# A change to a kernel

A Trainium2 kernel in Tile. Each change is traced through the code before it is run; then its result is given, and at the end why.

## The inputs

From the reference program:

~~~python
D_MODEL = 1024
BATCH = 1
SEQ = 256
DEPTH = 2
GRID_W = 64
CTX_LEN = 256
HEAD_DIM = 64
A_HEADS = 6
A_KV_HEADS = 2
WINDOW = 128
B_HEADS = 4
NA_ROWS = 8
NA_COLS = 16
C_HEADS = 6
C_KV_HEADS = 2
MIX_WIDTH = (A_HEADS + B_HEADS + C_HEADS) * HEAD_DIM
Q_BLOCK = 128
ROPE_BASE = 10000.0
N_EXPERTS = 16
N_EXPERT_GROUPS = 4
TOP_K = 2
D_EXPERT = 512
EXPERT_BLOCK = 512
N_MOD = 6
LN_EPS = 1e-6
QK_EPS = 1e-6
NEG_INF = -1e30
DEEPNORM_ALPHA = (2 * DEPTH) ** 0.25
DEEPNORM_BETA = (8 * DEPTH) ** -0.25
PROJ_SIZES = (A_HEADS * HEAD_DIM, A_KV_HEADS * HEAD_DIM, A_KV_HEADS * HEAD_DIM,
              B_HEADS * HEAD_DIM, B_HEADS * HEAD_DIM, B_HEADS * HEAD_DIM,
              C_HEADS * HEAD_DIM, C_KV_HEADS * HEAD_DIM, C_KV_HEADS * HEAD_DIM)
PROJ_WIDTH = sum(PROJ_SIZES)
VALUE_SLOTS = (2, 5, 8)
kernel_name = 'hybrid_dit_parallel_heads_grouped_moe'
_drawn_inputs = setup_inputs
def setup_inputs(seed: int = 0) -> dict:
    key = jax.random.key(seed)
    ks = jax.random.split(key, 21)
    nrm = jax.random.normal
    f32 = jnp.float32
    col_scale = np.concatenate([np.full((s,), DEEPNORM_BETA if i in VALUE_SLOTS else 1.0, np.float32)
                                for i, s in enumerate(PROJ_SIZES)])
    return {
        'x': nrm(ks[0], (BATCH, SEQ, D_MODEL), f32),
        'c': nrm(ks[1], (BATCH, D_MODEL), f32),
        'ctx': nrm(ks[2], (BATCH, CTX_LEN, D_MODEL), f32),
        'c_ctx': nrm(ks[3], (D_MODEL,), f32),
        'w_in': nrm(ks[4], (DEPTH, D_MODEL, PROJ_WIDTH), f32) * (D_MODEL ** -0.5) * jnp.asarray(col_scale),
        'w_out': nrm(ks[5], (DEPTH, MIX_WIDTH, D_MODEL), f32) * (MIX_WIDTH ** -0.5 * DEEPNORM_BETA),
        'sink': 0.5 * nrm(ks[6], (DEPTH, A_HEADS), f32),
        'rpb': 0.1 * nrm(ks[7], (DEPTH, B_HEADS, 2 * NA_ROWS - 1, 2 * NA_COLS - 1), f32),
        'q_gain': 1.0 + 0.05 * nrm(ks[8], (DEPTH, HEAD_DIM), f32),
        'k_gain': 1.0 + 0.05 * nrm(ks[9], (DEPTH, HEAD_DIM), f32),
        'w_ada': nrm(ks[10], (DEPTH, D_MODEL, N_MOD * D_MODEL), f32) * (0.1 * D_MODEL ** -0.5),
        'b_ada': 0.01 * nrm(ks[11], (DEPTH, N_MOD * D_MODEL), f32),
        'ln1_g': 1.0 + 0.05 * nrm(ks[12], (DEPTH, D_MODEL), f32),
        'ln1_b': 0.01 * nrm(ks[13], (DEPTH, D_MODEL), f32),
        'ln2_g': 1.0 + 0.05 * nrm(ks[14], (DEPTH, D_MODEL), f32),
        'ln2_b': 0.01 * nrm(ks[15], (DEPTH, D_MODEL), f32),
        'w_router': nrm(ks[16], (D_MODEL, N_EXPERTS), f32) * (D_MODEL ** -0.5),
        'router_bias': 0.01 * nrm(ks[17], (N_EXPERTS,), f32),
        'w1': nrm(ks[18], (DEPTH, N_EXPERTS, D_MODEL, D_EXPERT), f32) * (D_MODEL ** -0.5),
        'w3': nrm(ks[19], (DEPTH, N_EXPERTS, D_MODEL, D_EXPERT), f32) * (D_MODEL ** -0.5),
        'w2': nrm(ks[20], (DEPTH, N_EXPERTS, D_EXPERT, D_MODEL), f32) * (D_EXPERT ** -0.5 * DEEPNORM_BETA),
    }
def setup_inputs(seed=0):
    import zlib
    import numpy as np
    out = dict(_drawn_inputs(seed))
    spreads = {}
    factors = {'sink': 38.277, 'rpb': 22.873, 'q_gain': 8.0, 'k_gain': 5.395}
    for name, (base, spread) in spreads.items():
        noise = np.random.default_rng([zlib.crc32(name.encode()), seed]).standard_normal(out[name].shape)
        drawn = base * np.exp(spread * noise) if base else spread * noise
        out[name] = jnp.asarray(drawn.astype(out[name].dtype))
    for name, factor in factors.items():
        out[name] = (out[name] * factor).astype(out[name].dtype)
    return out
~~~

## The kernel

This version passes the check below. Parts that the changes do not touch are left out, as marked.

~~~python
from contextlib import ExitStack
import numpy as np
import concourse.bass as bass
import concourse.tile as tile
from concourse import mybir
from concourse._compat import with_exitstack
F32 = mybir.dt.float32
F32R = mybir.dt.float32r
BF16 = mybir.dt.bfloat16
I32 = mybir.dt.int32
U32 = mybir.dt.uint32
AF = mybir.ActivationFunctionType
ALU = mybir.AluOpType
AX = mybir.AxisListType
PSUM = bass.MemoryType.PSUM
DRAM = bass.MemoryType.DRAM
P = 128
D = 1024
KT = 8
L = 2
NT_LAT = 2
GRID_W = 64
N_TOK = 512
HD = 64
NE = 16
DE = 512
CAP = (112, 64)
ALPHA = float((2 * L) ** 0.25)
EPS = 1e-6
# ... lines 30 to 38 stand in the diff
for _n, _w in (("ident", 128), ("bmask", 64), ("cosx", 128), ("sinx", 128), ("iota", 128), ("ebase0", 16), ("ebase1", 16), ("obase0", 16), ("obase1", 16),
               ("ig", 4), ("ie", 16), ("aux", 4), ("tri", 128), ("maskA", 256), ("ones", 128)):
    if _n == "tri":
        N_KEEP = _off
    CONSTS[_n] = (_off, _w)
# ... lines 44 to 79 left out
def layers(ctx: ExitStack, tc: tile.TileContext, x_in, x_ctx, c_in, w_in, w_out, w_ada, rows_in, lnv, sink, gains, rpbp,
           w_router, rbias, w1, w3, w2, consts, ln2c, out, dbg=None):
    nc = tc.nc
    V, S, G, T = nc.vector, nc.scalar, nc.gpsimd, nc.tensor
    def dump(name, ap):
        if dbg is not None and name in dbg:
            nc.sync.dma_start(dbg[name], ap)
    cpool = ctx.enter_context(tc.tile_pool(name="const", bufs=1))
    xpool = ctx.enter_context(tc.tile_pool(name="xs", bufs=1))
    ring = ctx.enter_context(tc.tile_pool(name="ring", bufs=RING_A))
    wsp = ctx.enter_context(tc.tile_pool(name="wsp", bufs=3))
    sm = ctx.enter_context(tc.tile_pool(name="sm", bufs=6))
# ... lines 92 to 101 left out
    cosx = cc("cosx").rearrange("p (t d) -> p t d", t=2)
    sinx = cc("sinx").rearrange("p (t d) -> p t d", t=2)
    cbf = cpool.tile([P, P + N_CONST - N_KEEP], BF16, name="cbf")
    G.tensor_copy(cbf[:, :P], ident)
    with tc.tile_pool(name="ctmp", bufs=1) as ctmp:
# ... lines 107 to 128 left out
    V.memset(epsc, EPS)
    csil = cpool.tile([P, KT, 32], F32, name="csil")
    V.memset(csil, 0.0)
    S.activation(out=csil[:, :, 0:2], in_=cT, func=AF.Silu)
    lncol = cpool.tile([P, 2, KT], F32, name="lncol")
    G.dma_start(lncol, ln2c)
    def unit(src, pool=ring, tag="w"):
        t = pool.tile([P, 2048], F32, tag=tag, name="w")
        nc.sync.dma_start(t, src)
        return t
    def split_w(w, n=1024):
        h = wsp.tile([P, n], F32R, tag="wh", name="wh")
        lo = wsp.tile([P, n], F32R, tag="wl", name="wl")
        S.copy(h, w)
        V.tensor_tensor(out=lo, in0=w, in1=h.bitcast(F32), op=ALU.subtract)
        return h, lo
    def mm3(out_, ah, al, bh, bl, start, stop):
        T.matmul(out_, ah, bh, start=start, stop=False)
# ... lines 147 to 163 stand in the diff
    def norm(r, dst):
        st = sm.tile([P, 2, 6], F32, tag="bnst", name="st")
        for j in range(2):
            V.bn_stats(out=st[:, j], in_=r[:, j * 512:(j + 1) * 512])
        mv = sm.tile([P, 2], F32, tag="bnmv", name="mv")
        V.bn_aggr(out=mv, in_=st)
        sd = sm.tile([P, 1], F32, tag="sd", name="sd")
        S.activation(out=sd, in_=mv[:, 1:2], func=AF.Sqrt, bias=epsc)
        ve = sm.tile([P, 1], F32, tag="ve", name="ve")
        V.tensor_scalar(out=ve, in0=mv[:, 1:2], scalar1=EPS, scalar2=None, op0=ALU.add)
        y = sm.tile([P, 1], F32, tag="ny", name="y")
        V.reciprocal(y, sd)
        a = sm.tile([P, 1], F32, tag="na", name="a")
        V.scalar_tensor_tensor(out=a, in0=y, scalar=y, in1=ve, op0=ALU.mult, op1=ALU.mult)
        V.tensor_scalar(out=a, in0=a, scalar1=-0.5, scalar2=1.5, op0=ALU.mult, op1=ALU.add)
        V.tensor_tensor(out=y, in0=y, in1=a, op=ALU.mult)
        V.tensor_scalar(out=dst, in0=r, scalar1=mv[:, 0:1], scalar2=y, op0=ALU.subtract, op1=ALU.mult)
    def bcast(bcp, src_row):
        t = bcp.tile([P, D], F32, tag="bc", name="bc")
# ... lines 183 to 185 left out
    def spread_bias(lh):
        S.dma_start(toep[lh].rearrange("q r k -> r q k"),
# ... lines 188 to 193 left out
    ucol = [[cpool.tile([P, 2, KT], F32, name=f"ucol{l}{v}") for v in range(2)] for l in range(L)]
    def row_vec(l, v):
        t = adar.tile([P, 256], F32, tag="vec", name="vec")
        G.dma_start(t, rows_in[l, v].rearrange("(g c) -> g c", g=4).unsqueeze(1).broadcast_to([4, 32, 256]))
        return t
    def ada(l, v, ps, tag):
        base = row_vec(l, v)
# ... lines 201 to 207 stand in the diff
                             w[:, k * 1024 + g * 256:k * 1024 + g * 256 + 256], start=(k == 0), stop=(k == 1))
            if u == 0 and v in (1, 2, 4, 5):
                V.scalar_tensor_tensor(out=row, in0=acc[:, 0:256], scalar=1.0, in1=base, op0=ALU.add,
# ... lines 211 to 218 stand in the diff
                          acc[:, 0:256].rearrange("p (j g c) -> p g j c", j=2, g=4)[:, :, :, 0:2])
        elif v == 2:
            G.dma_start(modd[l][0], row)
        elif v == 3:
            keep["sh2"] = row
        elif v == 4:
            g2 = adar.tile([P, 256], F32, tag="row2", name="g2")
            V.tensor_tensor(out=g2, in0=row, in1=row_vec(l, 6), op=ALU.mult)
            G.dma_start(modd[l][1], g2)
            b2 = adar.tile([P, 256], F32, tag="row2", name="b2")
            V.tensor_tensor(out=b2, in0=row, in1=row_vec(l, 7), op=ALU.mult)
            V.tensor_tensor(out=b2, in0=b2, in1=keep["sh2"], op=ALU.add)
            G.dma_start(modd[l][2], b2)
        else:
            G.dma_start(modd[l][3], row)
# ... lines 234 to 247 stand in the diff
        n_q = n_out * P
# ... lines 249 to 255 stand in the diff
                wk = sa.enter_context(tc.tile_pool(name="wk", bufs=2, side="right"))
                att = xs if not last else xs[:, 2:4]
                heads = {"A": 6, "B": 4, "C": 6}
                col0 = {"A": 0, "B": 384, "C": 640}
                banks = {f"{g}{b}": (g, b, 0, heads[g]) for g in "ABC" for b in range(2)}
                if not last:
                    for g in "AC":
                        banks[g + "2"], banks[g + "3"] = (g, 2, 0, 4), (g, 2, 4, 6)
                    banks["B2"] = ("B", 2, 0, 4)
                pend = []
                bias = [None]
                nev = [0]
                def evac(out_, in_):
                    nev[0] += 1
                    if nev[0] % 2:
                        S.copy(out_, in_)
                    else:
                        V.tensor_copy(out_, in_)
                class Bank:
                    def __init__(self, key):
                        self.grp, self.b, self.h0, self.h1 = banks[key]
                        self.nb = 1 if self.b < 2 else 2
                        self.nh = self.h1 - self.h0
                        self.o = None
                        self.nm = sm.tile([P, self.nb, self.nh], F32, tag="nm", name="nm", bufs=3)
                        self.z = sm.tile([P, self.nb, self.nh], F32, tag="z", name="z", bufs=3)
                def scores(ps, bk, h):
                    grp, b, nb = bk.grp, bk.b, bk.nb
                    qk, nq = qkt[grp], heads[grp]
                    kv = h if grp == "B" else h % 2
                    kh, kl = nq + kv, nq + (8 - nq) + kv // 2
                    r = slice(64 * (kv % 2), 64 * (kv % 2) + 64)
                    s = ps.tile([P, 512], F32, tag="s", name="s")
                    i = h - bk.h0
                    for c in range(nb):
                        q = slice((b + c) * P, (b + c + 1) * P)
                        k = slice(0, 512) if nb == 1 else slice(256, 512)
                        so = s if nb == 1 else s[:, c * 256:(c + 1) * 256]
                        T.matmul(so, qk[:, h, q], qk[:, kh, k], start=True, stop=False)
                        T.matmul(so, qk[r, h, q], qk[r, kl, k], start=False, stop=nb == 2 or grp != "A")
                    if nb == 1 and grp == "A":
                        o = 128 * (1 - b)
                        T.matmul(s[:, o:o + 128], identb, maskb[:, b], start=False, stop=True)
                    if nb == 1 and grp == "B":
                        V.tensor_tensor(out=s[:, 0:256], in0=s[:, 0:256], in1=bias[0][:, b, h], op=ALU.add)
                    mx = sm.tile([P, 2], F32, tag="mx", name="mx")
                    V.reduce_max(out=mx[:, :nb], in_=s.rearrange("p (b k) -> p b k", b=nb), axis=AX.X)
                    scale = HD ** -0.5
                    nm = bk.nm[:, :, i]
                    if grp == "A":
                        V.tensor_scalar(out=nm, in0=mx[:, :nb], scalar1=-scale, scalar2=nsink[:, l * 6 + h:l * 6 + h + 1],
                                        op0=ALU.mult, op1=ALU.min)
                    else:
                        V.tensor_scalar(out=nm, in0=mx[:, :nb], scalar1=-scale, scalar2=None, op0=ALU.mult)
                    p_ = wk.tile([P, 512], F32, tag="p", name="p", bufs=3)
                    w = 512 // nb
                    for c in range(nb):
                        S.activation(out=p_[:, c * w:(c + 1) * w], in_=s[:, c * w:(c + 1) * w], func=AF.Exp,
                                     scale=scale, bias=bk.nm[:, c, i:i + 1], accum_out=bk.z[:, c, i:i + 1])
                    return p_
                def values(ps, po, bk, h, p_):
# ... lines 317 to 319 left out
                    if bk.o is None:
                        bk.o = po.tile([P, 512], F32, tag="o", name="o")
                    tp = ps.tile([P, 512], F32, tag="s", name="ptp")
# ... lines 323 to 327 left out
                    for c in range(nb):
                        oc = (c * nh + i) * HD
                        for k in range(nk):
                            T.matmul(bk.o[:, oc:oc + HD], pt[:, (c * nk + k) * P:(c * nk + k + 1) * P],
                                     vt[:, (2 * (nb - 1)) + k, v0:v0 + HD], start=(k == 0), stop=(k == nk - 1))
                    if h < bk.h1 - 1:
                        return
                    if bk.grp == "A":
                        es = sm.tile([P, nb, nh], F32, tag="es", name="es", bufs=2)
                        V.tensor_tensor(out=es, in0=bk.nm, in1=sinkb[:, l * 6 + bk.h0:l * 6 + bk.h1][:, None, :].to_broadcast(
                            [P, nb, nh]), op=ALU.add)
                        S.activation(out=es, in_=es, func=AF.Exp)
                        V.tensor_tensor(out=bk.z, in0=bk.z, in1=es, op=ALU.add)
                    rz = sm.tile([P, nb, nh], F32, tag="rz", name="rz", bufs=2)
                    V.reciprocal(rz, bk.z)
                    c0 = col0[bk.grp] + bk.h0 * HD
                    V.tensor_tensor(
                        out=att[:, bk.b:bk.b + nb, c0:c0 + nh * HD].rearrange("p c (h d) -> p c h d", d=HD),
                        in0=bk.o[:, :nb * nh * HD].rearrange("p (c h d) -> p c h d", c=nb, d=HD),
                        in1=rz.unsqueeze(3).to_broadcast([P, nb, nh, HD]), op=ALU.mult)
# ... lines 348 to 360 stand in the diff
                    ctab = sp.enter_context(tc.tile_pool(name="ctab", bufs=1, side="right")).tile(
                        [P, 2, 4, HD], F32, name="ctab")
                    wp = sp.enter_context(tc.tile_pool(name="wp", bufs=2, side="right"))
                    pp = sp.enter_context(tc.tile_pool(name="pp", bufs=4, space=PSUM))
# ... lines 365 to 372 stand in the diff
                        for t in range(2):
                            for i, tab in enumerate((cosx, sinx)):
                                G.tensor_tensor(out=ctab[:, t, 2 * qk + i], in0=tab[:, t],
                                                in1=gainb[:, l, 2 * qk + i], op=ALU.mult)
                    for r in range(2):
                        for k2 in range(4):
                            tp = ps.tile([P, 512], F32, tag="s", name="xtp")
                            for k in range(2):
                                for t in range(2):
                                    kt = 2 * k2 + k
                                    T.transpose(tp[:, (2 * k + t) * P:(2 * k + t + 1) * P],
                                                xs[:, 2 * r + t, kt * P:(kt + 1) * P], ident)
                            uf = wp.tile([P, 512], F32, tag="wa", name="uf")
                            for k in range(2):
                                kt = 2 * k2 + k
                                a = slice(k * 256, (k + 1) * 256)
                                sc, sh = ucol[l][0][:, r, kt:kt + 1], ucol[l][1][:, r, kt:kt + 1]
                                if k == 0:
                                    S.activation(out=uf[:, a], in_=tp[:, a], func=AF.Identity, scale=sc, bias=sh)
                                else:
                                    V.tensor_scalar(out=uf[:, a], in0=tp[:, a], scalar1=sc, scalar2=sh, op0=ALU.mult,
                                                    op1=ALU.add)
                            ufv = uf.rearrange("p (k c) -> p k c", k=2)
                            hh = uth[:, 2 * k2:2 * k2 + 2, r * 256:(r + 1) * 256]
                            S.copy(hh, ufv)
                            V.tensor_tensor(out=utl[:, 2 * k2:2 * k2 + 2, r * 256:(r + 1) * 256], in0=ufv,
                                            in1=hh.bitcast(F32), op=ALU.subtract)
                    dump(f"uth{l}", uth.bitcast(F32))
                    def rope(src, t, h0, h1, ca, sn):
                        n = h1 - h0
                        sh = src[:, h0 * HD:h1 * HD]
                        t1 = wp.tile([P, 512], F32, tag="wa", name="t1")
                        t2 = wp.tile([P, 512], F32, tag="wb", name="t2")
                        V.tensor_tensor(out=t1[:, :n * HD].rearrange("p (h d) -> p h d", d=HD),
                                        in0=sh.rearrange("p (h d) -> p h d", d=HD),
                                        in1=ca[:, None, :].to_broadcast([P, n, HD]), op=ALU.mult)
                        V.tensor_tensor(out=t2[:, :n * HD].rearrange("p (h s d) -> p h s d", s=2, d=32),
                                        in0=sh.rearrange("p (h s d) -> p h s d", s=2, d=32)[:, :, ::-1, :],
                                        in1=sn.rearrange("p (s d) -> p s d", s=2)[:, None].to_broadcast([P, n, 2, 32]),
# ... lines 412 to 453 stand in the diff
                            sv = src[:, :kc].rearrange("p (i x d) -> p i x d", x=2, d=HD)
                            qv = hl[:, :2 * kc].rearrange("p (i x d) -> p i x d", x=4, d=HD)
                            hh = qv[:, :, 0::3]
                            S.copy(hh, sv)
                            V.tensor_tensor(out=qv[:, :, 1:3], in0=sv, in1=hh.bitcast(F32), op=ALU.subtract)
                        kd = 2 * kc + nk * 2 * HD
                        sv = src[:, kc:512].rearrange("p (h d) -> p h d", d=HD)
                        hh = hl[:, 2 * kc:kd].rearrange("p (h x d) -> p h x d", x=2, d=HD)
                        S.copy(hh, sv.unsqueeze(2).to_broadcast([P, nk, 2, HD]))
                        V.tensor_tensor(out=hl[:, kd:kd + nk * HD].rearrange("p (h d) -> p h d", d=HD), in0=sv,
                                        in1=hh[:, :, 0].bitcast(F32), op=ALU.subtract)
                        a = 0 if lo == 0 else nq
                        n = 8 + nk // 2
                        while a < n:
                            m = min(4, n - a)
                            tp = ps.tile([P, 512], F32R, tag="s", name="qtp")
                            for i in range(m):
                                T.transpose(tp[:, i * P:(i + 1) * P], hl[:, (a + i) * P:(a + i + 1) * P], identr)
# ... lines 472 to 522 stand in the diff
                    ps = sp.enter_context(tc.tile_pool(name="ps_b", bufs=6, space=PSUM))
                    po = sp.enter_context(tc.tile_pool(name="po_b", bufs=2, space=PSUM))
                    oth = upool.tile([P, KT, n_q], F32R, tag="uth", name="oth")
                    otl = upool.tile([P, KT, n_q], F32R, tag="utl", name="otl")
                    bt = wk2.tile([P, 2, 4, 256], F32, name="bias")
                    for b in range(2):
                        for r2 in range(2):
                            r = 2 * b + r2
                            nc.sync.dma_start(
                                bt[64 * r2:64 * r2 + 64, b],
                                toep[l * 4:l * 4 + 4, :, 3 - r:7 - r].rearrange("h q r k -> q h (r k)"))
                    bv = bt.rearrange("p b h (k c) -> p (b h k) c", c=64)
# ... lines 535 to 546 stand in the diff
                            for k in range(4):
                                T.transpose(tp[:, k * P:(k + 1) * P], att[:, t, (a + k) * P:(a + k + 1) * P], ident)
                            tv = tp.rearrange("p (k c) -> p k c", c=P)
                            oh = oth[:, a:a + 4, t * P:(t + 1) * P]
                            S.copy(oh, tv)
                            V.tensor_tensor(out=otl[:, a:a + 4, t * P:(t + 1) * P], in0=tv, in1=oh.bitcast(F32),
                                            op=ALU.subtract)
                        if not last:
                            S.dma_start(xs[:, t], (x_in if t < 2 else x_ctx)[:, t % 2])
                    if l > 0:
                        lg, lb = [wk2.tile([P, D], F32, name=f"lnb{i}") for i in range(2)]
                        for i, tl in enumerate((lg, lb)):
                            G.dma_start(tl.rearrange("p (g c) -> p g c", g=4), ln_row(l - 1, 2 + i))
                        for t in range(n_out):
                            G.tensor_tensor(out=xs[:, t], in0=xs[:, t], in1=lg, op=ALU.mult)
                            G.tensor_tensor(out=xs[:, t], in0=xs[:, t], in1=lb, op=ALU.add)
# ... lines 563 to 569 stand in the diff
                pp = sp.enter_context(tc.tile_pool(name="po", bufs=5, space=PSUM))
                pt2 = sp.enter_context(tc.tile_pool(name="po2", bufs=2, space=PSUM))
                pr_ = sp.enter_context(tc.tile_pool(name="po3", bufs=1, space=PSUM))
                for grp in ([(0,), (1,)] if last else [(0, 1), (2, 3)]):
                    acc = {(t, n): pp.tile([P, 512], F32, tag="acc", name="oacc") for t in grp for n in range(2)}
                    for kt in range(KT):
                        wh, wl = split_w(units[kt // 2][:, (kt % 2) * 1024:(kt % 2) * 1024 + 1024])
                        for t in grp:
                            for n in range(2):
                                mm3(acc[t, n], oth[:, kt, t * P:(t + 1) * P], otl[:, kt, t * P:(t + 1) * P],
                                    wh[:, n * 512:(n + 1) * 512], wl[:, n * 512:(n + 1) * 512],
                                    start=(kt == 0), stop=(kt == 7))
                    r = grp[0] // 2
                    if grp[0] % 2 == 0:
                        g1, gg, bb = bcast(bcp, mod_row(l, 0, r)), bcast(bcp, mod_row(l, 1, r)), bcast(bcp, mod_row(l, 2, r))
                        lg, lb = bcast(bcp, ln_row(l, 0)), bcast(bcp, ln_row(l, 1))
                    for t in grp:
                        z = tmp.tile([P, D], F32, tag="z", name="z")
                        for n in range(2):
                            V.tensor_tensor(out=z[:, n * 512:(n + 1) * 512], in0=acc[t, n],
                                            in1=g1[:, n * 512:(n + 1) * 512], op=ALU.mult)
                        V.scalar_tensor_tensor(out=z, in0=xs[:, t], scalar=ALPHA, in1=z, op0=ALU.mult, op1=ALU.add)
                        norm(z, z)
                        u2 = tmp.tile([P, D], F32, tag="u2", name="u2", bufs=1)
                        V.tensor_tensor(out=u2, in0=z, in1=gg, op=ALU.mult)
                        V.tensor_tensor(out=u2, in0=u2, in1=bb, op=ALU.add)
                        nc.sync.dma_start(u2d[t * P:(t + 1) * P], u2)
                        G.tensor_tensor(out=xs[:, t], in0=z, in1=lg, op=ALU.mult)
                        G.tensor_tensor(out=xs[:, t], in0=xs[:, t], in1=lb, op=ALU.add)
                        lgt = pr_.tile([P, 512], F32, tag="lgt", name="lgt")
                        for hf in range(2):
                            tp = pt2.tile([P, 512], F32, tag="tp", name="u2p")
                            for k in range(4):
                                kt = hf * 4 + k
                                T.transpose(tp[:, k * P:(k + 1) * P], u2[:, kt * P:(kt + 1) * P], ident)
                            ut = tmp.tile([P, 512], F32, tag="u2t", name="ut")
                            S.copy(ut, tp)
                            for k in range(4):
                                kt = hf * 4 + k
                                T.matmul(lgt[:, 0:NE], ut[:, k * P:(k + 1) * P], wr[:, kt], start=(kt == 0),
# ... lines 610 to 617 stand in the diff
    def route(l, aff, nt, mp, ps):
        cap = CAP[l]
        sh = [P, nt, NE]
        tt = lambda nm, shape=sh, dt=F32: mp.tile(shape, dt, name=nm)
        sel = tt("sel")
        gs, g2 = tt("gs", [P, nt, 8]), tt("g2", [P, nt, 4])
        G.memset(gs, 4 * NEG)
        V.tensor_tensor(out=sel, in0=aff, in1=rbb[:, None, :].to_broadcast(sh), op=ALU.add)
        s4 = sel.rearrange("p t (g e) -> p (t g) e", e=4)
        hi, lo = tt("hi", [P, nt * 4, 2]), tt("lo", [P, nt * 4, 2])
        V.tensor_tensor(out=hi, in0=s4[:, :, 0::2], in1=s4[:, :, 1::2], op=ALU.max)
        V.tensor_tensor(out=lo, in0=s4[:, :, 0::2], in1=s4[:, :, 1::2], op=ALU.min)
        g2f = g2.rearrange("p t g -> p (t g)")
        h1 = tt("h1", [P, nt * 4])
        V.tensor_tensor(out=h1, in0=hi[:, :, 0], in1=hi[:, :, 1], op=ALU.min)
        V.tensor_tensor(out=g2f, in0=lo[:, :, 0], in1=lo[:, :, 1], op=ALU.max)
        V.tensor_tensor(out=hi[:, :, 0], in0=hi[:, :, 0], in1=hi[:, :, 1], op=ALU.max)
        V.tensor_tensor(out=g2f, in0=g2f, in1=h1, op=ALU.max)
        V.tensor_tensor(out=gs[:, :, 0:4], in0=hi[:, :, 0].rearrange("p (t g) -> p t g", g=4), in1=g2, op=ALU.add)
# ... lines 637 to 647 left out
        V.tensor_tensor(out=off, in0=cc("ig")[:, None, :].to_broadcast([P, nt, 4]),
                        in1=gi[:, :, 0:1].to_broadcast([P, nt, 4]), op=ALU.not_equal)
        V.scalar_tensor_tensor(out=s4, in0=off.rearrange("p t g -> p (t g)").unsqueeze(2).to_broadcast([P, nt * 4, 4]),
                               scalar=NEG, in1=s4, op0=ALU.mult, op1=ALU.add)
# ... lines 652 to 659 left out
        V.tensor_tensor(out=ohb, in0=ohs[0], in1=ohs[1], op=ALU.add)
        pp = ps.tile([P, 512], F32, tag="ix", name="posp")
# ... lines 662 to 668 left out
        V.tensor_scalar(out=posm, in0=ohb, scalar1=-1.0, scalar2=4096.0, op0=ALU.add, op1=ALU.mult)
        V.tensor_tensor(out=posm, in0=posm, in1=pp[:, 0:nt * NE].rearrange("p (t e) -> p t e", e=NE), op=ALU.add)
# ... lines 671 to 703 left out
    class Experts:
# ... lines 705 to 723 left out
        def transposed(self, src, n, tag):
            kk, cap, m2 = n // P, self.cap, self.m2
            h = m2.tile([P, kk, P], F32R, tag=tag + "h", name="h")
            lo = m2.tile([P, kk, P], F32R, tag=tag + "l", name="lo")
            for a in range(0, kk, 4):
                tp = self.ps2.tile([P, 512], F32, tag="tp", name="tp")
# ... lines 730 to 736 left out
        def up(self, m, x, us):
# ... lines 738 to 740 left out
            for u in range(2):
                for q in range(2):
                    wh, wl = split_w(us[u][:, q * 1024:(q + 1) * 1024])
                    for k in range(2):
                        kt = u * 4 + q * 2 + k
# ... lines 746 to 755 left out
        def result(self, hs, us, dst):
            cap = self.cap
            hh, hlo = self.transposed(hs, DE, "g")
            acc = [self.ps1.tile([P, 512], F32, tag=f"y{n}", name="yacc") for n in range(2)]
            for k in range(4):
                wh, wl = split_w(us[k // 2][:, (k % 2) * 1024:(k % 2) * 1024 + 1024])
# ... lines 762 to 768 left out
    def moe(l, ringb, u2d, aff, nt, sb, ahead):
# ... lines 770 to 772 left out
        with ExitStack() as st:
            mp = st.enter_context(tc.tile_pool(name="moe", bufs=1))
            with ExitStack() as sp:
                m2 = sp.enter_context(tc.tile_pool(name="moe2", bufs=2))
                ps1 = sp.enter_context(tc.tile_pool(name="ps1", bufs=1, space=PSUM))
                ps2 = sp.enter_context(tc.tile_pool(name="ps2", bufs=2, space=PSUM))
# ... lines 779 to 813 left out
            with tc.If(over > cap):
                with ExitStack() as so:
                    m2 = so.enter_context(tc.tile_pool(name="over", bufs=1))
                    mo = so.enter_context(tc.tile_pool(name="over1", bufs=1))
                    ps1 = so.enter_context(tc.tile_pool(name="ops1", bufs=1, space=PSUM))
                    ps2 = so.enter_context(tc.tile_pool(name="ops2", bufs=2, space=PSUM))
                    ex = Experts(l, nt, u2d, m2, ps1, ps2, 1)
                    ydo = dpool.tile([NE, n_ov, D], F32, name=f"ydo{l}")
                    with tc.For_i(0, NE, 1) as e:
# ... lines 823 to 829 left out
                        pc = mo.tile([P, nt], F32, name="pc")
# ... lines 831 to 850 left out
            for t in range(nt):
                y0, y1 = ys[t]
                S.mul(y0, y0, gates[0][:, t:t + 1])
                V.scalar_tensor_tensor(out=y0, in0=y1, scalar=gates[1][:, t:t + 1], in1=y0, op0=ALU.mult, op1=ALU.add)
                V.tensor_tensor(out=y0, in0=y0, in1=bcs[t // 2], op=ALU.mult)
                V.scalar_tensor_tensor(out=y0, in0=xs[:, t], scalar=ALPHA, in1=y0, op0=ALU.mult, op1=ALU.add)
                if l < L - 1:
                    norm(y0, xs[:, t])
                else:
                    z = tmp.tile([P, D], F32, tag="z", name="z")
                    norm(y0, z)
                    V.tensor_tensor(out=z, in0=z, in1=bcs[-2], op=ALU.mult)
                    V.tensor_tensor(out=z, in0=z, in1=bcs[-1], op=ALU.add)
                    nc.sync.dma_start(out[t * P:(t + 1) * P], z)
            dump(f"x2_{l}", xs)
    for l in range(L):
        with ExitStack() as sb:
# ... lines 868 to 874 stand in the diff
    deint = np.concatenate([np.arange(0, HD, 2), np.arange(1, HD, 2)])
    swap = np.concatenate([np.arange(1, HD, 2), np.arange(0, HD, 2)])
    head = lambda base, h, perm: base + h * HD + perm
    plain = np.arange(HD)
# ... lines 879 to 901 left out
    vec = np.concatenate([f("b_ada").reshape(L, 6, D), f("ln1_g")[:, None], f("ln1_b")[:, None]], 1)
# ... lines 903 to 920 left out
def kernel(**inputs):
# ... lines 922 to 926 left out
    for name in ORDER:
        a = np.ascontiguousarray(arr[name])
        feeds[f"in_{name}_dram"] = a
        args.append(nc.dram_tensor(f"in_{name}_dram", a.shape, mybir.dt.from_np(a.dtype), kind="ExternalInput").ap())
    args.append(nc.dram_tensor("out_0_dram", (256, D), F32, kind="ExternalOutput").ap())
# ... lines 932 to 935 left out
~~~

## The check

Each version is built for the chip and then run in the instruction-level simulator with its race detector on. The run must end, and the outputs must be finite and agree with the reference within bounds. A version can fail by a data race, a semaphore race, a deadlock, NaN or inf, wrong values, a read of memory that it has not written, or a refusal by the build. The simulator fills memory that was never written with NaN and refuses most reads of bytes that still belong to an earlier tile. Tile gives a tile its slot at its first write; tiles of one tag take their slots in the order in which the code first writes them, while other ready work may be reordered; a deadlock over slots is found when the kernel is built.

## Change 1, to the kernel above

~~~diff
--- before.py
+++ after.py
@@ -30,9 +30,9 @@
 NEG = -1e30
 RPB_W = 127
 BIG_TOK = 16384.0
-RING_A = 4
+RING_A = 3
 ADA_EARLY = 4
-RING_B = 6
+RING_B = 7
 A_ORDER = (0, 3, 1, 4, 2, 5)
 CONSTS = {}
 _off = 0
@@ -147,17 +147,17 @@
         T.matmul(out_, ah, bl, start=False, stop=False)
         T.matmul(out_, al, bh, start=False, stop=stop)
     def rsqrt(v, n):
-        yi = sm.tile([P, n], I32, tag="rs_i", name="yi")
+        yi = sm.tile([P, n], I32, tag="rs_i", bufs=2, name="yi")
         V.tensor_scalar(out=yi, in0=v.bitcast(I32), scalar1=1, scalar2=None, op0=ALU.logical_shift_right)
-        y = sm.tile([P, n], F32, tag="rs_y", name="y")
+        y = sm.tile([P, n], F32, tag="rs_y", bufs=2, name="y")
         V.tensor_scalar(out=y.bitcast(I32), in0=yi, scalar1=-1.0, scalar2=float(0x5F3759DF), op0=ALU.mult,
                         op1=ALU.add)
         for _ in range(3):
-            a = sm.tile([P, n], F32, tag="rs_a", name="a")
+            a = sm.tile([P, n], F32, tag="rs_a", bufs=2, name="a")
             V.tensor_tensor(out=a, in0=y, in1=y, op=ALU.mult)
-            b = sm.tile([P, n], F32, tag="rs_b", name="b")
+            b = sm.tile([P, n], F32, tag="rs_b", bufs=2, name="b")
             V.scalar_tensor_tensor(out=b, in0=a, scalar=-0.5, in1=v, op0=ALU.mult, op1=ALU.mult)
-            y2 = sm.tile([P, n], F32, tag="rs_y", name="y2")
+            y2 = sm.tile([P, n], F32, tag="rs_y", bufs=2, name="y2")
             V.scalar_tensor_tensor(out=y2, in0=b, scalar=1.5, in1=y, op0=ALU.add, op1=ALU.mult)
             y = y2
         return y
@@ -201,7 +201,7 @@
         row = adar.tile([P, 256], F32, tag="row", name="row")
         for u in range(4):
             w = unit(w_ada[l, v, u])
-            acc = ps.tile([P, 512], F32, tag=tag, name="ada")
+            acc = ps().tile([P, 512], F32, tag=tag, name="ada")
             for k in range(2):
                 for g in range(4):
                     T.matmul(acc[32 * g:32 * g + 32, 0:256], csil[:, 2 * u + k],
@@ -211,8 +211,10 @@
                                        op1=ALU.add)
             else:
                 V.tensor_tensor(out=row, in0=acc[:, 0:256], in1=base if u == 0 else row, op=ALU.add)
+            if u < 3:
+                yield
         if v < 2:
-            acc = ps.tile([P, 512], F32, tag=tag, name="adat")
+            acc = ps().tile([P, 512], F32, tag=tag, name="adat")
             for j in range(2):
                 T.transpose(acc[:, j * 128:(j + 1) * 128], row[:, j * 128:(j + 1) * 128], ident)
             V.tensor_copy(ucol[l][1 - v].rearrange("p r (g j) -> p g j r", g=4),
@@ -234,14 +236,21 @@
     first_units = []
     keep = {}
     adar = ctx.enter_context(tc.tile_pool(name="adar", bufs=2))
-    def one_ada(ps, tag, a, v):
-        ada(a, v, ps, tag)
-        if (a, v) == (1, 1):
-            sc, sh = ucol[1]
-            t = sm.tile([P, 2, KT], F32, tag="fold", name="fold")
-            V.tensor_tensor(out=t, in0=sc, in1=lncol[:, 1][:, None, :].to_broadcast([P, 2, KT]), op=ALU.mult)
-            V.tensor_tensor(out=sh, in0=sh, in1=t, op=ALU.add)
-            V.tensor_tensor(out=sc, in0=sc, in1=lncol[:, 0][:, None, :].to_broadcast([P, 2, KT]), op=ALU.mult)
+    def ada_steps(ps, tag, todo):
+        for a, v in todo:
+            yield from ada(a, v, ps, tag)
+            if (a, v) == (1, 1):
+                fold_norm()
+            yield
+    def all_of(steps):
+        for _ in steps:
+            pass
+    def fold_norm():
+        sc, sh = ucol[1]
+        t = sm.tile([P, 2, KT], F32, tag="fold", name="fold")
+        V.tensor_tensor(out=t, in0=sc, in1=lncol[:, 1][:, None, :].to_broadcast([P, 2, KT]), op=ALU.mult)
+        V.tensor_tensor(out=sh, in0=sh, in1=t, op=ALU.add)
+        V.tensor_tensor(out=sc, in0=sc, in1=lncol[:, 0][:, None, :].to_broadcast([P, 2, KT]), op=ALU.mult)
     def pre_moe(l, sb):
         last = l == L - 1
         n_out = 2 if last else 4
@@ -249,7 +258,8 @@
         with ExitStack() as st:
             upool = st.enter_context(tc.tile_pool(name="upool", bufs=1))
             with ExitStack() as sa:
-                ada_todo = [(l, v) for v in range(2 if l == 0 else ADA_EARLY, 6)]
+                now = {}
+                more_ada = ada_steps(lambda: now["ps"], "s", [(l, v) for v in range(2 if l == 0 else ADA_EARLY, 6)])
                 ap_ = sa.enter_context(tc.tile_pool(name="attn", bufs=1, side="right"))
                 qkt = {}
                 vt = ap_.tile([P, 4, 512], F32, name="vt")
@@ -348,13 +358,14 @@
                 def drain(ps, po, keep_n):
                     while len(pend) > keep_n:
                         values(ps, po, *pend.pop(0))
-                def attend(ps, po, key, depth):
-                    if key not in banks:
-                        return
-                    bk = Bank(key)
-                    for h in range(bk.h0, bk.h1):
-                        pend.append((bk, h, scores(ps, bk, h)))
-                        drain(ps, po, depth)
+                def blocks(keys, depth):
+                    for key in keys:
+                        if key in banks:
+                            bk = Bank(key)
+                            for h in range(bk.h0, bk.h1):
+                                pend.append((bk, h, scores(now["ps"], bk, h)))
+                                drain(now["ps"], now["po"], depth)
+                                yield
                 uth = upool.tile([P, KT, N_TOK], F32R, tag="uth", name="uth")
                 utl = upool.tile([P, KT, N_TOK], F32R, tag="utl", name="utl")
                 with ExitStack() as sp:
@@ -365,8 +376,7 @@
                     ps = sp.enter_context(tc.tile_pool(name="ps", bufs=3, space=PSUM))
                     po = sp.enter_context(tc.tile_pool(name="po", bufs=1, space=PSUM))
                     if l == 0:
-                        one_ada(ps, "s", 0, 1)
-                        one_ada(ps, "s", 0, 0)
+                        all_of(ada_steps(lambda: ps, "s", [(0, 1), (0, 0)]))
                         nc.sync.dma_start(xs[:, 0:2], x_in)
                         nc.sync.dma_start(xs[:, 2:4], x_ctx)
                     for qk in range(2):
@@ -412,42 +422,30 @@
                                         op=ALU.mult)
                         V.tensor_tensor(out=t1[:, :n * HD], in0=t1[:, :n * HD], in1=t2[:, :n * HD], op=ALU.add)
                         return t1
-                    def finish(grp, t, acc, lo):
-                        if grp == "V":
-                            S.copy(vt[:, t], acc)
-                            return
+                    def finish(grp, t, src, lo, rs=None):
                         nq = heads[grp]
                         nk = 8 - nq
                         kc = nq * HD
-                        src = acc
+                        if grp not in qkt:
+                            qkt[grp] = ap_.tile([P, 10, N_TOK], F32R, tag="qkC" if grp == "C" else "qkAB",
+                                                name=f"qk{grp}")
                         if grp == "A" and t < 2:
-                            src = rope(acc, t, 0, 8, cosx[:, t], sinx[:, t])
+                            src = rope(src, t, 0, 8, cosx[:, t], sinx[:, t])
                         elif grp == "C":
-                            src = qt = wp.tile([P, 512], F32, tag="wc", name="qt", bufs=1)
-                            n0 = lo // HD
-                            sq = wp.tile([P, 512], F32, tag="wb", name="sq")
-                            S.activation(out=sq[:, lo:], in_=acc[:, lo:], func=AF.Square)
-                            ss = sm.tile([P, 8], F32, tag="ss", name="ss")
-                            V.tensor_reduce(out=ss[:, n0:], in_=sq[:, lo:].rearrange("p (h d) -> p h d", d=HD),
-                                            axis=AX.X, op=ALU.add)
-                            V.tensor_scalar(out=ss[:, n0:], in0=ss[:, n0:], scalar1=1.0 / HD, scalar2=EPS,
-                                            op0=ALU.mult, op1=ALU.add)
-                            rs = rsqrt(ss[:, n0:], 8 - n0)
                             for h0, h1, i in ((0, 6, 0), (6, 8, 2)):
-                                if h0 < n0:
+                                if h0 * HD < lo:
                                     continue
                                 n = h1 - h0
-                                dst = qt[:, h0 * HD:h1 * HD].rearrange("p (h d) -> p h d", d=HD)
+                                dst = src[:, h0 * HD:h1 * HD].rearrange("p (h d) -> p h d", d=HD)
                                 if t < 2:
-                                    t1 = rope(acc, t, h0, h1, ctab[:, t, i], ctab[:, t, i + 1])
+                                    t1 = rope(src, t, h0, h1, ctab[:, t, i], ctab[:, t, i + 1])
                                     t1 = t1[:, :n * HD].rearrange("p (h d) -> p h d", d=HD)
                                 else:
-                                    t1 = acc[:, h0 * HD:h1 * HD].rearrange("p (h d) -> p h d", d=HD)
-                                    V.tensor_tensor(out=dst, in0=t1,
+                                    V.tensor_tensor(out=dst, in0=dst,
                                                     in1=gainb[:, l, i][:, None, :].to_broadcast([P, n, HD]),
                                                     op=ALU.mult)
                                     t1 = dst
-                                V.tensor_tensor(out=dst, in0=t1, in1=rs[:, h0 - n0:h1 - n0].unsqueeze(2).to_broadcast(
+                                V.tensor_tensor(out=dst, in0=t1, in1=rs[:, t * 8 + h0:t * 8 + h1].unsqueeze(2).to_broadcast(
                                     [P, n, HD]), op=ALU.mult)
                         hl = wp.tile([P, 1280], F32R, tag="hl", name="hl")
                         if lo == 0:
@@ -472,51 +470,74 @@
                             evac(qkt[grp][:, a:a + m, t * P:(t + 1) * P],
                                  tp[:, :m * P].rearrange("p (i c) -> p i c", c=P))
                             a += m
-                    accs = {}
-                    def project(grp, u):
-                        ci = "VABC".index(grp)
-                        lo = [0, 0] + [0 if not last or grp == "V" else 256 if grp == "B" else 384] * 2
-                        if u == 0:
-                            accs[grp] = [pp.tile([P, 512], F32, tag="pp", name=f"pj{t}") for t in range(4)]
-                        acc = accs[grp]
-                        w = first_units.pop(0) if first_units else unit(w_in[l, ci * 2 + u])
-                        for q in range(2):
-                            wh, wl = split_w(w[:, q * 1024:(q + 1) * 1024])
-                            for k in range(2):
-                                kt = u * 4 + q * 2 + k
-                                for t in range(4):
-                                    a, b = k * 512 + lo[t], k * 512 + 512
-                                    mm3(acc[t][:, lo[t]:], uth[:, kt, t * P:(t + 1) * P],
-                                        utl[:, kt, t * P:(t + 1) * P], wh[:, a:b], wl[:, a:b],
-                                        start=(kt == 0), stop=(kt == 7))
-                        if u == 1:
-                            if grp != "V":
-                                qkt[grp] = ap_.tile([P, 10, N_TOK], F32R, tag="qkC" if grp == "C" else "qkAB",
-                                                    name=f"qk{grp}")
+                    lows = {g: [0, 0] + [0 if not last or g == "V" else 256 if g == "B" else 384] * 2 for g in "VABC"}
+                    def project(grp):
+                        lo = lows[grp]
+                        acc = [pp.tile([P, 512], F32, tag="pp", name=f"pj{t}") for t in range(4)]
+                        for kt in range(KT):
+                            if kt % 4 == 0:
+                                w = first_units.pop(0) if first_units else unit(w_in[l, "VABC".index(grp) * 2 + kt // 4])
+                            if kt % 2 == 0:
+                                q = kt % 4 // 2
+                                wh, wl = split_w(w[:, q * 1024:(q + 1) * 1024])
                             for t in range(4):
-                                finish(grp, t, acc[t], lo[t])
-                    def next_ada(ps):
-                        if ada_todo:
-                            one_ada(ps, "s", *ada_todo.pop(0))
-                    for g in "VA":
-                        for u in range(2):
-                            project(g, u)
+                                a, b = kt % 2 * 512 + lo[t], kt % 2 * 512 + 512
+                                mm3(acc[t][:, lo[t]:], uth[:, kt, t * P:(t + 1) * P],
+                                    utl[:, kt, t * P:(t + 1) * P], wh[:, a:b], wl[:, a:b],
+                                    start=(kt == 0), stop=(kt == 7))
+                            if kt < KT - 1:
+                                yield
+                        if grp == "V":
+                            for t in range(4):
+                                evac(vt[:, t], acc[t])
+                            yield
+                            return
+                        if grp != "B":
+                            for t in range(4):
+                                c = wp.tile([P, 512], F32, tag="wc", name="pc", bufs=4)
+                                evac(c[:, lo[t]:], acc[t][:, lo[t]:])
+                                acc[t] = c
+                        rs = None
+                        if grp == "C":
+                            ss = sm.tile([P, 4, 8], F32, tag="ss", name="ss", bufs=1)
+                            if last:
+                                V.memset(ss, 1.0)
+                            for t in range(4):
+                                sq = wp.tile([P, 512], F32, tag="wb", name="sq")
+                                S.activation(out=sq[:, lo[t]:], in_=acc[t][:, lo[t]:], func=AF.Square)
+                                V.tensor_reduce(out=ss[:, t, lo[t] // HD:],
+                                                in_=sq[:, lo[t]:].rearrange("p (h d) -> p h d", d=HD), axis=AX.X,
+                                                op=ALU.add)
+                            ss = ss.rearrange("p t h -> p (t h)")
+                            V.tensor_scalar(out=ss, in0=ss, scalar1=1.0 / HD, scalar2=EPS, op0=ALU.mult, op1=ALU.add)
+                            rs = rsqrt(ss, 32)
+                        todo.extend((grp, t, acc[t], lo[t], rs) for t in range(4))
+                        yield
+                    todo = []
+                    def tidy():
+                        if todo:
+                            finish(*todo.pop(0))
+                    now.update(ps=ps, po=po)
+                    all_of(project("V"))
+                    all_of(project("A"))
                     if l == 0:
                         for lh in range(L * 4):
                             spread_bias(lh)
-                    attend(ps, po, "A0", 1)
-                    project("C", 0)
-                    next_ada(ps)
-                    attend(ps, po, "A1", 1)
-                    project("C", 1)
-                    next_ada(ps)
-                    attend(ps, po, "A2", 1)
-                    attend(ps, po, "A3", 1)
-                    project("B", 0)
-                    next_ada(ps)
-                    attend(ps, po, "C0", 1)
-                    project("B", 1)
-                    next_ada(ps)
+                    ab = blocks(("A0", "A1", "A2", "A3"), 1)
+                    for i, _ in enumerate(project("C")):
+                        if i < 4:
+                            tidy()
+                        elif i < KT - 1:
+                            next(ab, None)
+                    for i, _ in enumerate(project("B")):
+                        if i < 4:
+                            tidy()
+                        next(ab, None)
+                    for _ in ab:
+                        next(more_ada, None)
+                    for _ in blocks(("C0", "C1"), 1):
+                        tidy()
+                        next(more_ada, None)
                     drain(ps, po, 0)
                 with ExitStack() as sp:
                     wk2 = sp.enter_context(tc.tile_pool(name="wk2", bufs=1, side="right"))
@@ -535,12 +556,11 @@
                     G.tensor_scalar(out=bv, in0=bv, scalar1=HD ** 0.5, scalar2=None, op0=ALU.mult)
                     G.tensor_tensor(out=bv, in0=bv, in1=cc("bmask")[:, None, :].to_broadcast([P, 32, 64]), op=ALU.add)
                     bias[0] = bt
-                    for key in ("C1", "B0", "B1", "C2", "C3", "B2"):
-                        attend(ps, po, key, 2)
-                        next_ada(ps)
+                    now.update(ps=ps, po=po)
+                    for _ in blocks(("B0", "B1", "C2", "C3", "B2"), 2):
+                        next(more_ada, None)
                     drain(ps, po, 0)
-                    while ada_todo:
-                        next_ada(ps)
+                    all_of(more_ada)
                     for t in range(n_out):
                         for a in range(0, KT, 4):
                             tp = ps.tile([P, 512], F32, tag="s", name="otp")
@@ -563,7 +583,7 @@
             ringb = sb.enter_context(tc.tile_pool(name="ringb", bufs=RING_B, side="right"))
             bcp = st.enter_context(tc.tile_pool(name="bc", bufs=5))
             tmp = st.enter_context(tc.tile_pool(name="tmp", bufs=2))
-            units = [unit(w_out[l, u]) for u in range(4)]
+            units = [unit(w_out[l, u]) if u < 3 else unit(w_out[l, u], ringb, "wb") for u in range(4)]
             u2d = dpool.tile([n_out * P, D], F32, name=f"u2d{l}")
             aff = sm.tile([P, n_out, NE], F32, tag="aff", bufs=1, name="aff")
             with ExitStack() as sp:
@@ -610,8 +630,7 @@
                                          stop=(kt == 7))
                         S.activation(out=aff[:, t], in_=lgt[:, 0:NE], func=AF.Sigmoid)
                 if l == 0:
-                    for v in range(ADA_EARLY):
-                        one_ada(pt2, "tp", 1, v)
+                    all_of(ada_steps(lambda: pt2, "tp", [(1, v) for v in range(ADA_EARLY)]))
                 dump(f"x1_{l}", xs)
                 dump(f"aff{l}", aff)
         return ringb, u2d, aff
@@ -868,7 +887,7 @@
             ringb, u2d, aff = pre_moe(l, sb)
             def ahead():
                 if l == 0:
-                    first_units.extend(unit(w_in[1, u]) for u in (0, 1, 2, 3, 6))
+                    first_units.extend(unit(w_in[1, u]) for u in (0, 1, 2, 3, 6)[:RING_A])
             moe(l, ringb, u2d, aff, 2 if l == L - 1 else 4, sb, ahead)
 def arrange(inp):
     f = lambda n: np.asarray(inp[n])
~~~

### Trace

1. The diff, hunk by hunk.
 - Constants: `RING_A` 4→3, `RING_B` 6→7 (8192-byte slots).
 - `rsqrt`: tags rs_i, rs_y, rs_a, rs_b get `bufs=2`.
 - `ada` becomes a generator; `ps` is now a callable; it yields after u = 0, 1, 2.
 - `one_ada` becomes `ada_steps`, `all_of`, `fold_norm`.
 - `ada_todo` becomes the generator `more_ada`, with `now`.
 - `attend` becomes the generator `blocks`.
 - `finish`: the V branch and the Square/reduce part move out; `src` and `rs` come in; qkt is made inside.
 - `project` is a generator over kt; tag wc has 4 slots, ss is [P,4,8] with one slot, and `todo`/`tidy` are added.
 - Second attention phase: C1 leaves the list, and `all_of(more_ada)` ends it.
 - `units`: the fourth w_out unit comes from `ringb`, tag "wb".
 - Layer 1's early ada uses `all_of`; `first_units` is cut to `[:RING_A]`.

2. Does `rs_y` with two slots cycle? y takes slot 0. Trip 1: y2 takes slot 1 and reads y. Trip 2: y2 takes slot 0, whose last reader was trip 1's final op. Trip 3 takes slot 1 and is returned. Each wait points to an earlier op. The returned tile lives in `todo` until C's four finishes, and the next rsqrt call is in the next layer. rs_a and rs_b die within a trip. Closed.

3. Can a suspended `ada` hold something wrong? `w` and `acc` are made and consumed between two yields: `acc = ps().tile(...)` comes after the resume, so it takes the pool current then. The first phase sets `now.update(ps=ps, po=po)` before any `next(more_ada, None)`, and the second resets it before its loop. The v<2 transpose follows u=3 without a yield. No PSUM tile spans the closing of `ps`. What stays live is `row`, from `adar`, which outlives both layers.

4. Tag row, two slots: row(0,2), row(0,3), row(0,4), row(0,5). Row(0,4) takes the slot of row(0,2), read last by the modd[0][0] DMA. Row(0,5) takes the slot of row(0,3) or of row(0,4), both last read in v=4 (row(0,3) by b2 through `keep["sh2"]`), earlier in the code. Across layers, row(1,3) stays until layer 1's v=4: row(1,4) takes the slot of row(1,2), and row(1,5) waits for b2. No wait points forward. `fold_norm` still follows (1,1), after (1,0) wrote the other ucol tile.

5. `project` by hand. kt=0 takes w and splits q=0; kt=1 reuses wh, wl with a=512+lo; kt=2 splits q=1 (2%4//2); kt=4 takes the second unit; kt=7 stops the group. That equals the old u*4+q*2+k order. There are seven yields (i=0..6), the tail, then i=7. The held `wh`/`wl` sit in `wsp` (three slots per tag); `tidy` and `blocks` call neither `split_w` nor `unit`, so between the yields they ask for no slot of `wsp` or of the ring.

6. Is qkA complete before A0 reads it? `all_of(project("A"))` puts four entries in `todo`. During C, i=0..3 call `tidy`, t=0..3; `next(ab, None)` starts at i=4. The four column blocks of qkA precede the first score. At i=7 neither branch runs, and `todo` holds C's four.

7. During B, i=0..3 finish C0..C3 (one tile each) and run ab steps; i=4..7 only ab steps. Layer 0 has 6+6+4+2=18 A heads: 3 in C, 8 in B, 7 in `for _ in ab`. Layer 1 has 12, one left. C0's first score comes after the C finishes.

8. qkAB shares a slot in the bufs=1 pool. Could qkB wait on an A score issued later? qkB is made at B's first finish, inside `for _ in blocks(("C0", "C1"), 1)`, after ab is exhausted, so every A score is earlier. The pending `values` of the last A head uses `p_` and vt, not qkt. The twelve C heads give twelve `tidy` calls and B needs four; all occur while `wp` and `ps` are open. B0 in the second phase therefore has all its data.

9. PSUM: ps 3 + po 1 + pp 4 = 8 banks. V's accumulators leave by `evac`, A's and C's by `evac` into wc, before the next project's first matmul in the code. B's four stay until their finishes, and no project follows. The groups have one bank each: `first_mm` clears bits over the whole bank, per the Trainium skill (PSUM), and separate tiles keep that apart. The C1 block in the first phase uses po with one slot: at depth 1, C1's first score is followed by the values of C0's last head, which evacuates C0's o before C1's first value. The same holds at A3→C0. `drain(ps, po, 0)` empties pend before the pools close.

10. wc with four slots: A's copies are released by A's finishes (i=0..3 of C); C's copies are written after i=6. Closed. In layer 1 only `c[:, 384:]` is written for t=2, 3. Square reads `[lo:]`; `finish` skips h0=0 since 0<384 and takes h0=6; hl takes `src[:, kc:512]`, kc=384, and the query half is guarded by `lo == 0`. For B lo=256=kc. No unwritten byte is read there.

11. ss: layer 0 writes all 32 columns; layer 1 has `V.memset(ss, 1.0)` and then reductions into 0:8, 0:8, 6:8, 6:8. The [P,32] rsqrt sees only defined, positive values. Head h of tile t is at t*8+h, matching `rs[:, t * 8 + h0:t * 8 + h1]`.

12. In-place C: for t<2 `rope(src, ...)` reads heads h0..h1 into t1, then dst = t1·rs overwrites those heads; the second pass touches 6..8 only. For t≥2, dst·gain then ·rs is elementwise on the same addresses. Overlap trouble named by the Trainium skill for VectorE concerns shifted operands in 2-port modes; here output and input coincide, and a two-tensor op has no such mode. `sq` and t2 share wb with two slots; neither outlives its call.

13. Legality: `evac` is a PSUM→SBUF fp32 copy on ScalarE or VectorE. B's finish reads PSUM as one input and SBUF as the other, which is allowed. GpSimd gets no PSUM operand.

14. Rings. w_out's units 0..2 fill the three ring slots, and unit 3 is in ringb. Both token groups read all four, and layer 1's early ada asks for ring slots only after the last group's splits. `ahead` then loads w_in[1] units 0, 1, 2; layer 1 pops 0, 1 (V), 2 (A), and the next is `unit(w_in[1, 1*2+1])` = 3, then 6, 7 for C and 4, 5 for B. Indices match, and unit 3 waits for V's first unit only. ringb is opened before `units`. The expert loads are left out; whether they share tag "wb" cannot be read. If they used another tag the ring would double in size, but `unit` already had a `tag` argument that no printed old call sets, so some unseen call does.

15. Space. Attention phase: ring −8192, wc +3·2048 = +6144, so less. MoE phase: 3+7 = 4+6 slots, no change. In `sm`: rs tags 4·6·32=768 → 4·2·128=1024, ss 192 → 128, net +192 bytes. The total cannot be formed.

16. Second phase: depth 2, p_ with three slots, starting from an empty pend. B0, B1, C2, C3, B2 keep at most two banks open, as po_b allows. `all_of(more_ada)` writes modd before `mod_row` is read, through tracked DRAM tiles.

17. Weighing: no fault is met on the printed lines. The riskiest new access is the late write of qkB into qkA's slot, closed by `for _ in ab:` running all A scores before the first B `tidy`. Left over are the unseen tag of the expert loads and 192 bytes in `sm`. A pass is expected.

Verdict before the run: it passes the check (chance of passing: 83 in 100).

### Result

The version passed the check.

## Why change 1 passed

A near version deadlocked:

~~~text
DeadlockException: Deadlock detected!
Tile w_2558 (needed by I-2559, InstDMACopy from kernel.py::137) is waiting for a slot of tag 'w' (without tag= or offset=, a tile's tag is its name) of pool 'ring' (bufs=3); all of that tag's slots are held by w_2552, w_2554, w_2556.
Tile bc_2945 (needed by I-2946, InstDMACopy from kernel.py::183) is waiting for a slot of tag 'bc' (without tag= or offset=, a tile's tag is its name) of pool 'bc' (bufs=5); all of that tag's slots are held by bc_2703, bc_2705, bc_2707, bc_2709, bc_2711.
[cut]
~~~

From that version to this one:

~~~diff
--- before.py
+++ after.py
@@ -584,5 +584,5 @@
             bcp = st.enter_context(tc.tile_pool(name="bc", bufs=5))
             tmp = st.enter_context(tc.tile_pool(name="tmp", bufs=2))
-            units = [unit(w_out[l, u]) for u in range(4)]
+            units = [unit(w_out[l, u]) if u < 3 else unit(w_out[l, u], ringb, "wb") for u in range(4)]
             u2d = dpool.tile([n_out * P, D], F32, name=f"u2d{l}")
             aff = sm.tile([P, n_out, NE], F32, tag="aff", bufs=1, name="aff")
~~~

The tight place is the output projection. `for grp in ([(0,), (1,)] if last else [(0, 1), (2, 3)])` walks all eight `kt` for the first group before the second, and each walk reads `units[kt // 2]`. `units[0]` is therefore still needed at the second group's `kt` 0 and 1, while the first group cannot reach `kt` 6 without `units[3]`. All four units must be resident together.

Before the change `RING_A = 4` held exactly four. With `RING_A = 3` a fourth ring tile would wait for one of the first three. Their last reads are in the second group's `split_w` calls, which first write new `wh` and `wl` tiles; tiles of one tag are first written in code order, so these come behind the first group's splits of that fourth tile, and the wait closes a cycle. The passing line sends the fourth to `unit(w_out[l, u], ringb, "wb")`, a separate pool opened just before.

The near version differs only in this line. Its message says `w_2558` waits for tag 'w' of 'ring' (bufs=3), held by `w_2552`, `w_2554` and `w_2556`: likely the four w_out units. The wait of `bc_2945`, with five `bc` tiles held, is likely a consequence: a later row load behind a first group that cannot finish. The slot rule comes from the message, the read order from the code. That deadlock is found at build, so no program reaches a chip. Chip behaviour of the passing version: not run.

The trace in hindsight. Step 14 decided the matter: units 0..2 fill three ring slots, unit 3 lies in `ringb`, and both token groups read all four. It did not draw out the cycle that a fourth ring tile would cause, and step 17 ranked the qkB slot reuse as riskiest instead; that reuse also holds, by the order step 8 gives. The recounts stand: 18 A heads split 3, 8 and 7; 8 PSUM banks; 192 more bytes in `sm`. The unseen use of tag "wb" in step 14 was an inference from left-out lines, and step 15 could not form a total; the pass settles that the build found space and slots. `mod_row` in step 16 also rested on left-out lines.

To carry over. When a ring loses a slot, count the tiles whose last read lies in a second pass over the same list; if they exceed the slots, check that the extra one goes to another tag or pool with a slot it can get.
